# A change to a kernel

A Trainium2 kernel in raw Bass. Each change is traced through the code before it is run; then its result is given, and at the end why.

## The inputs

From the reference program:

~~~python
D_MODEL = 1024
BATCH = 1
SEQ = 256
DEPTH = 1
CHUNK = 64
Q_BLOCK = 128
EPS = 1e-6
CONV_WIDTH = D_MODEL
CONV_K = 3
N_HEADS = D_MODEL // 128
QK_NOPE = 128
QK_ROPE = 64
QK_HEAD = QK_NOPE + QK_ROPE
V_HEAD = D_MODEL // N_HEADS
Q_LORA = (3 * D_MODEL) // 8
KV_LORA = D_MODEL // 4
ROPE_BASE = 10000.0
COL_SIZES = (CONV_WIDTH, CONV_WIDTH, CONV_WIDTH, Q_LORA, KV_LORA, QK_ROPE, D_MODEL, D_MODEL)
D_IN_ALL = sum(COL_SIZES)
COL_SPLITS = tuple(int(v) for v in np.cumsum(COL_SIZES)[:-1])
N_GROUPS = 4
EXPERTS_PER_GROUP = 8
N_EXPERTS = N_GROUPS * EXPERTS_PER_GROUP
TOP_K = 2
D_EXPERT = D_MODEL // 4
kernel_name = 'hybrid_conv_mla_hmoe_block'
_drawn_inputs = setup_inputs
def setup_inputs(seed: int = 0) -> dict:
    key = jax.random.key(seed)
    ks = jax.random.split(key, 24)
    f32 = jnp.float32
    nrm = lambda k, shape, s: jax.random.normal(k, shape, f32) * s
    L = DEPTH
    x = jax.random.normal(ks[0], (BATCH, SEQ, D_MODEL), f32)
    c = jax.random.normal(ks[1], (BATCH, D_MODEL), f32)
    offsets = jax.random.randint(ks[2], (BATCH, 1), 0, 4096, dtype=jnp.int32)
    positions = (offsets + jnp.arange(SEQ, dtype=jnp.int32)[None, :]).astype(jnp.int32)
    return {
        'x': x,
        'c': c,
        'positions': positions,
        'w_ada': nrm(ks[3], (L, D_MODEL, 6 * D_MODEL), D_MODEL ** -0.5),
        'b_ada': nrm(ks[4], (L, 6 * D_MODEL), 0.01),
        'norm1_g': 1.0 + nrm(ks[5], (L, D_MODEL), 0.02),
        'w_in': nrm(ks[6], (L, D_MODEL, D_IN_ALL), D_MODEL ** -0.5),
        'conv_w': nrm(ks[7], (L, CONV_K, CONV_WIDTH), CONV_K ** -0.5),
        'q_a_norm_g': 1.0 + nrm(ks[8], (L, Q_LORA), 0.02),
        'w_q_b': nrm(ks[9], (L, Q_LORA, N_HEADS * QK_HEAD), Q_LORA ** -0.5),
        'kv_a_norm_g': 1.0 + nrm(ks[10], (L, KV_LORA), 0.02),
        'w_kv_b': nrm(ks[11], (L, KV_LORA, N_HEADS * (QK_NOPE + V_HEAD)), KV_LORA ** -0.5),
        'q_norm_g': 1.0 + nrm(ks[12], (L, QK_HEAD), 0.02),
        'k_norm_g': 1.0 + nrm(ks[13], (L, QK_HEAD), 0.02),
        'w_o': nrm(ks[14], (L, D_MODEL, D_MODEL), D_MODEL ** -0.5),
        'norm2_g': 1.0 + nrm(ks[15], (L, D_MODEL), 0.02),
        'w_router_group': nrm(ks[16], (L, D_MODEL, N_GROUPS), D_MODEL ** -0.5),
        'b_router_group': nrm(ks[17], (L, N_GROUPS), 0.01),
        'w_router_expert': nrm(ks[18], (L, D_MODEL, N_EXPERTS), D_MODEL ** -0.5),
        'b_router_expert': nrm(ks[19], (L, N_EXPERTS), 0.01),
        'w_exp_gate': nrm(ks[20], (L, N_GROUPS, EXPERTS_PER_GROUP, D_MODEL, D_EXPERT), D_MODEL ** -0.5),
        'w_exp_up': nrm(ks[21], (L, N_GROUPS, EXPERTS_PER_GROUP, D_MODEL, D_EXPERT), D_MODEL ** -0.5),
        'w_exp_down': nrm(ks[22], (L, N_GROUPS, EXPERTS_PER_GROUP, D_EXPERT, D_MODEL), D_EXPERT ** -0.5),
    }
def setup_inputs(seed=0):
    import zlib
    import numpy as np
    out = dict(_drawn_inputs(seed))
    spreads = {}
    factors = {'q_a_norm_g': 8.0,
     'kv_a_norm_g': 8.0,
     'q_norm_g': 8.0,
     'k_norm_g': 8.0,
     'b_router_group': 24.895,
     'b_router_expert': 19.973,
     'norm2_g': 4.406}
    for name, (base, spread) in spreads.items():
        noise = np.random.default_rng([zlib.crc32(name.encode()), seed]).standard_normal(out[name].shape)
        drawn = base * np.exp(spread * noise) if base else spread * noise
        out[name] = __import__('jax').numpy.asarray(drawn.astype(out[name].dtype))
    for name, factor in factors.items():
        out[name] = (out[name] * factor).astype(out[name].dtype)
    return out
~~~

## The kernel

This version passes the check below. Parts that the changes do not touch are left out, as marked.

~~~python
from contextlib import ExitStack
import concourse.bass as bass
from concourse import mybir
# ... lines 4 to 9 stand in the diff
PI = 3.14159265358979
P = 128
D = 1024
T = 256
KT = D // P
TT = T // P
HEADS = 8
NOPE, ROPE = 128, 64
QK = NOPE + ROPE
QL, KVL = 384, 256
GROUPS, PER_GROUP = 4, 8
EXPERTS = GROUPS * PER_GROUP
FF = 256
SLOTS = 2 * T
WIN = 32
EPS = 1e-6
LOW = -1.0e30
CHUNK = 64
# ... lines 28 to 34 stand in the diff
    for name, width in widths:
        out[name] = (at, width)
        at += width
# ... lines 38 to 40 left out
CONST, N_CONST = places(CONST_WIDTHS)
ADA_ITEMS, ADA_TILES = 12, 4
ADA_COLS = KT * ADA_TILES * P
# ... lines 44 to 58 left out
SPLIT, LAST = 6, 7
IN_ROUNDS = ROUNDS * LAST
CHUNK_COLS = 2048
# ... lines 62 to 73 stand in the diff
        def sb(name, shape, dt=F32):
            return ctx.enter_context(nc.sbuf_tensor(name, shape, dt))
        def sem(name):
            return ctx.enter_context(nc.semaphore(name))
        ps = ctx.enter_context(nc.psum_tensor("ps", [P, 8, 512], F32))
        wex = sb("wex", [P, BIG_COLS])
        ex_place = [wex[:, s * (GU_COLS + DOWN_COLS):(s + 1) * (GU_COLS + DOWN_COLS)] for s in range(OWN + 2)]
        last_gu = wex[:, (OWN + 2) * (GU_COLS + DOWN_COLS):(OWN + 2) * (GU_COLS + DOWN_COLS) + GU_COLS]
        conv_w = wex[:, CONV_AT:CONV_AT + CONV_COLS]
# ... lines 83 to 89 stand in the diff
        xT = sb("xT", [P, KT, T])
        act2 = sb("act2", [P, 2 * KT, T])
        hT = act2[:, 0:KT, :]
        merged = act2[:, KT:2 * KT, :]
        h2_rows = merged.rearrange("p (t a) n -> p t (a n)", t=TT)
        small = sb("small", [P, N_SMALL])
        const = sb("const", [P, N_CONST])
        ones = sb("ones", [P, P])
        eps_q = sb("eps_q", [P, 1])
# ... lines 99 to 109 stand in the diff
            a = work_at[0]
            work_at[0] += cols
            assert work_at[0] <= WORK
            return work[0:parts, a:a + cols]
        v_sb = piece(2 * P).rearrange("p (a b) -> p a b", a=2)
        scores = probs = piece(P + T)
        pT = piece(P + T)
# ... lines 117 to 125 stand in the diff
        q_lat = piece(3 * T).rearrange("p (k n) -> p k n", k=3)
        kv_lat = piece(2 * T).rearrange("p (k n) -> p k n", k=2)
        q_sq = piece(T)
        k_sq = piece(T)
        q_n = piece(T)
        q_x = merged[:, KT - 1, :]
        t_gate = piece(T)
# ... lines 133 to 142 stand in the diff
        sel_both = piece(4 * WIN).rearrange("p (c t n) -> p c t n", c=2, t=TT)
        rows_sb = piece(T)
        xw = piece(KT * WIN).rearrange("p (k n) -> p k n", k=KT)
# ... lines 146 to 154 stand in the diff
        lg = piece(72).rearrange("p (t n) -> p t n", t=TT)
        g_work = piece(4 * 8).rearrange("p (a t n) -> p a t n", a=4, t=TT)
        s_work = piece(24).rearrange("p (a t) -> p a t", a=12)
        slot_tok = piece(4).rearrange("p (c t) -> p c t", c=2)
        e_work = rows_sb[:, 0:128].rearrange("p (a t n) -> p a t n", a=2, t=TT)
        oh = comb_both[:, 0:192].rearrange("p (a t n) -> p a t n", a=3, t=TT)
# ... lines 161 to 169 stand in the diff
        split_head = act2[:, 0:KT, :].rearrange("p a n -> p (a n)")
        def place_gu(place, k):
            if place == SPLIT:
# ... lines 173 to 181 left out
        table = sb("table", [1, EXPERTS + 1], I32)
# ... lines 183 to 185 left out
        def co(name, parts=P):
            a, w = CONST[name]
            return const[0:parts, a:a + w]
        ident, before = co("ident"), co("before")
        gate_rows = sm("gate_rows")
# ... lines 191 to 202 left out
        dve_step = sem("dve_step")
# ... lines 204 to 213 left out
        kss_ready, qss_ready, swap_ready = sem("kss_ready"), sem("qss_ready"), sem("swap_ready")
        rk_sqrt, qs_sqrt, kq_ready = sem("rk_sqrt"), sem("qs_sqrt"), sem("kq_ready")
        zxc_ready, zx_copied, u_done = sem("zxc_ready"), sem("zx_copied"), sem("u_done")
        s_ready, max_ready, exp_done, p_ready = sem("s_ready"), sem("max_ready"), sem("exp_done"), sem("p_ready")
        zbg_ready, conv_gate_ready, y_done = sem("zbg_ready"), sem("conv_gate_ready"), sem("y_done")
# ... lines 219 to 222 left out
        part_ready, bias_ready, router_ready = sem("part_ready"), sem("bias_ready"), sem("router_ready")
        lgt_ready, lgt_copied, lg_ready, lg_done = sem("lgt_ready"), sem("lgt_copied"), sem("lg_ready"), sem("lg_done")
        h2r_ready, h2r_copied = sem("h2r_ready"), sem("h2r_copied")
# ... lines 226 to 240 stand in the diff
        def windows_before(eng, e):
            return eng.value_load(table[0:1, bass.ds(e, 1)], min_val=0, max_val=WINDOWS)
        @block.sync
        def _(sp):
# ... lines 245 to 284 left out
            sp.dma_start(ident, const_d[:, 0:P]).then_inc(ident_landed, 16)
# ... lines 286 to 304 left out
            def pair_load(j, i):
                sp.dma_start(ada_pair[i % 2], ada_d[4 + j][:, i * ADA_PAIR:(i + 1) * ADA_PAIR]).then_inc(pair_landed[i % 2], 16)
# ... lines 307 to 368 left out
            def next_expert(s, e, following):
                upto = windows_before(sp, e + 1)
                if e < LAST or e >= EXPERTS - EX_SLOTS - 8:
# ... lines 372 to 378 left out
            for e in range(EXPERTS - EX_SLOTS):
# ... lines 380 to 385 left out
        def _(pool):
            for h in range(HEADS):
                half = slice(ROPE * (h % 2), ROPE * (h % 2 + 1))
# ... lines 389 to 400 stand in the diff
                    rows = slice(c * T, (c + 1) * T)
                    nc.gpsimd.tensor_scalar(comb_both[:, rows], slot_row[:, rows], lane_now, None, ALU.is_equal).then_inc(comb_half, 1)
# ... lines 403 to 412 stand in the diff
            nc.scalar.activation(c_rep[:], sm("c").unsqueeze(2).broadcast_to([P, KT, WIN]), ACT.Silu).then_inc(c_ready, 1)
            nc.scalar.activation(c_col[:], sm("c"), ACT.Silu).then_inc(c_ready, 1)
            act.wait_ge(setup_done, 4)
            nc.scalar.activation(stat[:, 14:15], eps_1[:], ACT.Sqrt)
            act.wait_ge(x_landed, 16)
            for a in range(2):
                nc.scalar.activation(merged[:, 4 * a:4 * a + 4, :], xT[:, 4 * a:4 * a + 4, :], ACT.Square).then_inc(xsq_ready, 1)
            act.wait_ge(xss_ready, 1)
            nc.scalar.activation(rms[:, 0:T], ps[:, 3, T:2 * T], ACT.Sqrt, bias=eps_1[:], scale=1.0 / (WIN * D)).then_inc(r1_ready, 1)
            for n in range(4):
                act.wait_ge(ada_done, n + 1)
                nc.scalar.copy(merged[:, n, 0:P], ps[:, (0, 5)[n % 2], 0:P]).then_inc(ada_copied, 1)
# ... lines 425 to 428 left out
            nc.scalar.activation(merged[:, 0:2, :], ps[:, 1, :], ACT.Square)
            nc.scalar.activation(merged[:, 2:4, :], ps[:, 2, :], ACT.Square)
            nc.scalar.activation(merged[:, 4, :], ps[:, 4, 0:T], ACT.Square)
            nc.scalar.activation(k_rope_sq, ps[:, 4, T:2 * T], ACT.Square).then_inc(lat_sq_ready, 1)
            act.wait_ge(lat_ss_ready, 1)
            nc.scalar.activation(rms[:, 0:T], ps[:, 3, 0:T], ACT.Sqrt, bias=eps_1[:], scale=1.0 / QL)
            nc.scalar.activation(rms[:, T:2 * T], ps[:, 3, T:2 * T], ACT.Sqrt, bias=eps_1[:], scale=1.0 / KVL).then_inc(lat_rms_ready, 1)
            def conv_input(h):
                act.wait_ge(zxc_ready, h + 1)
                nc.scalar.copy(zx, ps[:, 5, 0:T]).then_inc(zx_copied, 1)
            def conv_gate(h):
                act.wait_ge(zbg_ready, h + 1)
                nc.scalar.activation(t_gate, ps[:, 6, T:2 * T], ACT.Tanh, scale=0.5).then_inc(conv_gate_ready, 1)
            conv_input(0)
            conv_gate(0)
            for h in range(HEADS):
                act.wait_ge(qk_ready, h + 1)
                nc.scalar.activation(q_sq, ps[:, 0, 0:T], ACT.Square)
                last = nc.scalar.activation(k_sq, ps[:, 0, T:2 * T], ACT.Square)
# ... lines 448 to 452 left out
                if h > 0:
                    act.wait_ge(merged_ready, h)
                nc.scalar.activation(m_gate, ps[:, 7, 0:T], ACT.Tanh, scale=0.5).then_inc(mla_gate_ready, 1)
# ... lines 456 to 462 stand in the diff
                    conv_input(h + 1)
                act.wait_ge(max_ready, h + 1)
                nc.scalar.activation(probs[:, 0:P], scores[:, 0:P], ACT.Exp, bias=stat[:, 6:7], scale=stat[:, 2:3], accum_out=stat[:, 8:9])
                nc.scalar.activation(probs[:, P:P + T], scores[:, P:P + T], ACT.Exp, bias=stat[:, 7:8], scale=stat[:, 3:4], accum_out=stat[:, 9:10]).then_inc(exp_done, 1)
                if h < GATE_HEAD:
                    act.wait_ge(ada_done, h + 5)
                    nc.scalar.copy(ada_rows, ps[:, 0, 0:P]).then_inc(ada_copied, 1)
                if h + 1 < HEADS:
                    conv_gate(h + 1)
                act.wait_ge(pT_ready, h + 1)
                nc.scalar.copy(pT, ps[:, 4, 0:P + T]).then_inc(pT_copied, 1)
            act.wait_ge(p_ready, HEADS)
            nc.scalar.activation(rs_tok[:, 0:1], eps_1[:], ACT.Sqrt)
            for a in range(4):
                act.wait_ge(x2_ready, a + 1)
                nc.scalar.activation(x2_sq[a], xT[:, 2 * a:2 * a + 2, :], ACT.Square).then_inc(x2sq_ready, 1)
            act.wait_ge(lgt_ready, 1)
            nc.scalar.copy(sq_sums, ps[:, 7, 0:T]).then_inc(sq_sums_copied, 1)
            act.wait_ge(lg_ready, 1)
            nc.scalar.activation(rs_tok, ps[:, 6, 0:128].rearrange("p (t n) -> p t n", t=TT)[:, :, 36], ACT.Sqrt, bias=eps_1[:], scale=1.0 / D).then_inc(rs_ready, 1)
            act.wait_ge(r2_ready, 1)
            for t in range(TT):
                for b in range(2):
                    act.wait_ge(h2r_ready, 1 + b)
                    nc.scalar.mul(h2_rows[:, t, b * 512:b * 512 + 512], ps[:, ROW_BANK[b][t], :], r_tok[:, t:t + 1]).then_inc(h2r_copied, 1)
            act.wait_ge(gdiff_ready, 1)
            for t in range(TT):
                last = nc.scalar.activation(g_work[:, 1, t, :], g_work[:, 1, t, :], ACT.Exp, scale=r_tok[:, t:t + 1])
            last.then_inc(gexp_ready, 1)
            act.wait_ge(ediff_ready, 1)
            for t in range(TT):
                last = nc.scalar.activation(s_work[:, 6, t:t + 1], s_work[:, 5, t:t + 1], ACT.Exp, scale=r_tok[:, t:t + 1])
# ... lines 495 to 502 stand in the diff
                nc.scalar.activation(silu_t, ps[:, 1, 0:2 * WIN], ACT.Silu).then_inc(silu_done, 1)
            for i in range(2):
                q = 2 * i + 1
                act.wait_ge(bank_done, q + 1)
                nc.scalar.copy(out_tiles[:, 2 * q:2 * q + 2, :], ps[:, 4 + q, :].rearrange("p (m n) -> p m n", m=2)).then_inc(out_odd, 1)
# ... lines 508 to 510 left out
        def _(pe):
            def mm(out, lhsT, rhs, start, stop, **kw):
                return nc.tensor.matmul(out, lhsT, rhs, start=start, stop=stop, **kw)
            def ada_item(items, out, depth):
                w = items.rearrange("p (k c) -> p k c", k=KT)
                for k in depth:
                    for q in range(4):
                        last = mm(out[q * WIN:(q + 1) * WIN, :], c_rep[:, k, :], w[:, k, q * P:(q + 1) * P], k == 0, k == KT - 1)
# ... lines 519 to 527 left out
            def ada_turn(n):
# ... lines 529 to 533 left out
                nc.tensor.transpose(ps[:, (6, 7)[n % 2], 0:P], merged[:, n, 0:P], ident).then_inc(ada_turned, 1)
# ... lines 535 to 554 left out
            mm(ps[:, 3, T:2 * T], ones[:], rope_t, True, True).then_inc(xss_ready, 1)
# ... lines 556 to 596 left out
            mm(ps[:, 0, 0:T], co("swap"), k_r, True, True).then_inc(kswap_ready, 1)
# ... lines 598 to 605 left out
            def attend(h):
                pe.wait_ge(pT_copied, h + 1)
                mm(ps[:, 2, T:2 * T], v_sb[:, 0, :], pT[:, 0:T], True, False)
                mm(ps[:, 2, T + P:2 * T], v_sb[:, 1, :], pT[:, T:T + P], False, True).then_inc(o_ready, 1)
# ... lines 610 to 632 left out
            for h in range(HEADS):
# ... lines 634 to 668 left out
                mm(ps[:, 3, 0:T], ones[:], k_sq, True, True).then_inc(kss_ready, 1)
                for t in range(TT):
                    last = mm(ps[:, 4, t:t + 1], q_sq[:, t * P:(t + 1) * P], ones[:, 0:1], True, True)
                last.then_inc(qss_ready, 1)
                if h % 2 == 0:
                    pe.wait_ge(qx_ready, h // 2 + 1)
                    mm(ps[:, 1, T:2 * T], co("swap"), q_x, True, True).then_inc(swap_ready, 1)
# ... lines 676 to 688 left out
                mm(ps[:, 3, P:P + T], q_r[rope, P:T], k_r[rope, :], False, True).then_inc(s_ready, 1)
# ... lines 690 to 697 left out
                if h < GATE_HEAD:
                    pe.wait_ge(ada_copied, h + 5)
                    nc.tensor.transpose(ps[:, 0, P:2 * P], ada_rows, ident).then_inc(ada_turned, 1)
# ... lines 701 to 714 left out
                nc.tensor.transpose(ps[:, 4, 2 * P:3 * P], probs[:, 2 * P:3 * P], ident).then_inc(pT_ready, 1)
# ... lines 716 to 745 left out
            for t in range(TT):
                mm(ps[:, 6, 64 * t:64 * t + 36], logits_t[:, t * P:(t + 1) * P], co("fold")[:, 0:36], True, True, skip_group_check=True)
            pe.wait_ge(sq_sums_copied, 1)
            for t in range(TT):
                last = mm(ps[:, 6, 64 * t + 36:64 * t + 37], sq_sums[:, t * P:(t + 1) * P], co("fold")[:, 36:37], False, True, skip_group_check=True)
            last.then_inc(lg_ready, 1)
            turn_x2(13)
            def open_with_residual(m):
                return mm(ps[:, 4 + m // 2, (m % 2) * T:(m % 2 + 1) * T], ident, xT[:, m, :], m % 2 == 0, True, skip_group_check=True)
            open_with_residual(2)
            pe.wait_ge(onehot_ready, 1)
            mm(ps[:, 1, 0:64], before, oh[:, 2].rearrange("p t n -> p (t n)"), True, False, skip_group_check=True)
            mm(ps[:, 1, 32:96].rearrange("p (a n) -> p a n", a=2), ones[:], oh[:, 2, 0, :].unsqueeze(1).broadcast_to([P, 2, EXPERTS]), False, False, skip_group_check=True)
            mm(ps[:, 1, 64:96], ones[:], oh[:, 2, 1, :], False, True, skip_group_check=True).then_inc(rank_ready, 1)
# ... lines 760 to 768 left out
            def spread(bank, columns):
                for c in range(2):
                    for t in range(TT):
                        last = mm(ps[:, bank, c * T + t * P:c * T + (t + 1) * P], columns[:, c, t:t + 1].broadcast_to([P, P]), ident, True, True)
                last.then_inc(spread_ready, 1)
            def gather(n):
                pe.wait_ge(sel_ready, n + 1)
                for t in range(TT):
                    for q in range(4):
                        last = mm(ps[q * WIN:(q + 1) * WIN, 3, 0:T], sel[:, t, :], h2_rows[:, t, q * T:(q + 1) * T], t == 0, t == TT - 1)
                last.then_inc(rows_ready, 1)
            def turn_rows(n):
                pe.wait_ge(rows_copied, n + 1)
# ... lines 782 to 789 stand in the diff
                for h in range(2):
                    for q in range(4):
                        last = combined_quarter(q, h)
                last.then_inc(combined, 1)
            bound_at, bound, bound_next = pe.alloc_register("bound_at"), pe.alloc_register("bound"), pe.alloc_register("bound_next")
            def passes():
                return pe.Fori(pe.snap(bound_at, min_val=0, max_val=WINDOWS), pe.snap(bound, min_val=1, max_val=WINDOWS))
# ... lines 797 to 799 left out
            def window(place, use, n, following):
# ... lines 801 to 803 left out
                for k in range(KT):
                    for q in range(4):
                        last = mm(ps[q * WIN:(q + 1) * WIN, 0, 0:P], xw[:, k, :], place_gu(place, k)[:, q * P:(q + 1) * P], k == 0, k == KT - 1)
                last.then_inc(gu_ready, 1)
                gather(n + 1)
                if following is not None:
                    pe.reg_load(bound_next, table[0:1, bass.ds(following, 1)])
                pe.wait_ge(gu_copied, n + 1)
                nc.tensor.transpose(ps[:, 1, 0:P], gu_sb, ident).then_inc(gu_turned, 1)
# ... lines 813 to 816 left out
                for f in range(2):
                    for q in range(4):
                        last = mm(ps[q * WIN:(q + 1) * WIN, 2, 0:T], act_t[:, f * WIN:(f + 1) * WIN], wdn[:, f, q, :], f == 0, f == 1)
                last.then_inc(down_ready, 1)
            gather(0)
            spread(1, slot_tok)
            pe.wait_ge(table_ready, 1)
            pe.reg_mov(bound_at, 0)
# ... lines 825 to 832 stand in the diff
                        window(s, i + 1, n, i * LAST + (s + 2))
                    next_bound()
            for e in range(IN_ROUNDS, EXPERTS):
                with passes() as n:
                    if e == IN_ROUNDS:
                        window(LAST, 1, n, e + 2)
                    else:
                        window(e - IN_ROUNDS - 1, ROUNDS + 1, n, e + 2 if e + 2 <= EXPERTS else None)
                next_bound()
            at = pe.snap(bound_at, min_val=1, max_val=WINDOWS)
            pe.wait_ge(y_copied, at + 1)
            pe.wait_ge(comb_ready, at + 1)
# ... lines 845 to 849 left out
        def _(dve):
# ... lines 851 to 854 left out
            def link(ins):
                chain[0] += 1
                ins.then_inc(dve_step, 1)
                dve.wait_ge(dve_step, step_value(chain[0]))
            v.memset(ones[:], 1.0).then_inc(setup_done, 1)
            v.memset(eps_1[:], EPS).then_inc(setup_done, 1)
            v.memset(eps_q[:], EPS * QK).then_inc(setup_done, 1)
# ... lines 862 to 865 left out
            def angles(out, quarter):
                link(v.tensor_scalar(out, posf, 1.0 / (2 * PI), quarter, ALU.mult, ALU.add))
                link(v.tensor_scalar(out, out, MAGIC, None, ALU.add))
                link(v.tensor_scalar(out, out, MAGIC, None, ALU.subtract))
# ... lines 870 to 905 left out
            v.tensor_scalar(k_r, ps[:, 4, T:2 * T], sm("gk_rope"), None, ALU.mult).then_inc(krope_ready, 1)
# ... lines 907 to 919 left out
            v.tensor_tensor(stat[:, 15:16], sm("gq_nope"), sm("gk_nope"), ALU.mult).then_inc(lat_norm_ready, 1)
# ... lines 921 to 928 left out
            def conv_gated(h):
                dve.wait_ge(conv_gate_ready, h + 1)
                link(v.scalar_tensor_tensor(conv_t, ps[:, 6, 0:T], 0.5, conv_t, ALU.mult, ALU.mult))
                v.scalar_tensor_tensor(merged[:, h, :], t_gate, 1.0, conv_t, ALU.add, ALU.mult).then_inc(y_done, 1)
            def merge(h):
# ... lines 934 to 937 left out
                v.scalar_tensor_tensor(merged[:, h, :], o_t, 0.5, merged[:, h, :], ALU.mult, ALU.add).then_inc(merged_ready, 1)
# ... lines 939 to 954 left out
            for h in range(HEADS):
# ... lines 956 to 961 left out
                link(v.tensor_scalar(q_n, ps[:, 0, 0:T], stat[:, 15:16], None, ALU.mult))
# ... lines 963 to 968 left out
                    dve.wait_ge(swap_ready, h // 2 + 1)
                    link(v.tensor_tensor(rope_t, sin_t, ps[:, 1, T:2 * T], ALU.mult))
                    link(v.tensor_tensor(q_r, q_r, rope_t, ALU.add))
# ... lines 972 to 979 stand in the diff
                    conv_taps(h + 1)
                else:
# ... lines 982 to 985 left out
                    v.tensor_tensor(w_router, w_router, a12[:, 1, :].unsqueeze(2).broadcast_to([P, KT, 36]), ALU.mult).then_inc(router_ready, 1)
                    v.tensor_tensor(turn_by, ident.unsqueeze(1).broadcast_to([P, KT, P]), a12[:, 1, :].unsqueeze(2).broadcast_to([P, KT, P]), ALU.mult).then_inc(router_ready, 1)
                dve.wait_ge(qs_sqrt, h + 1)
                v.reciprocal(stat[:, 2:4], stat[:, 0:2])
                dve.wait_ge(s_ready, h + 1)
                mask = co("mask")
                v.tensor_tensor_reduce(out=scores[:, 0:P], in0=ps[:, 3, 0:P], in1=mask[:, P:T], scale=1.0, scalar=2 * LOW,
                                       op0=ALU.add, op1=ALU.max, accum_out=stat[:, 4:5])
                link(v.tensor_tensor_reduce(out=scores[:, P:P + T], in0=ps[:, 3, P:P + T], in1=mask, scale=1.0, scalar=2 * LOW,
                                            op0=ALU.add, op1=ALU.max, accum_out=stat[:, 5:6]))
                v.scalar_tensor_tensor(stat[:, 6:8], stat[:, 4:6], -1.0, stat[:, 2:4], ALU.mult, ALU.mult).then_inc(max_ready, 1)
                dve.wait_ge(exp_done, h + 1)
                link(v.reciprocal(stat[:, 10:12], stat[:, 8:10]))
                link(v.tensor_scalar(probs[:, 0:P], probs[:, 0:P], stat[:, 10:11], None, ALU.mult))
                v.tensor_scalar(probs[:, P:P + T], probs[:, P:P + T], stat[:, 11:12], None, ALU.mult).then_inc(p_ready, 1)
                if h < GATE_HEAD:
                    dve.wait_ge(ada_turned, h + 5)
                    v.tensor_tensor(mod[:, 4 * h + 16:4 * h + 20], ps[:, 0, P:2 * P].rearrange("p (a c) -> p a c", c=WIN)[:, :, 0:1].rearrange("p a c -> p (a c)"),
                                    sm("b_ada", 4 * h + 16, 4), ALU.add).then_inc(mod_ready, 1)
                else:
                    dve.wait_ge(ada_done, h + 5)
                    rows = gate_rows[:, (h - GATE_HEAD) * P:(h - GATE_HEAD + 1) * P]
# ... lines 1008 to 1024 left out
            v.tensor_copy(slot_now, co("slot_no"))
            link(v.tensor_copy(lane_now, co("lane_no")))
            dve.wait_ge(lgt_ready, 1)
            v.tensor_copy(logits_t, ps[:, 5, 0:T]).then_inc(lgt_copied, 1)
            dve.wait_ge(rs_ready, 1)
            dve.wait_ge(bias_ready, 1)
            for t in range(TT):
                last = v.scalar_tensor_tensor(lg[:, t, :], sm("b_router"), rs_tok[:, t:t + 1], ps[:, 6, 64 * t:64 * t + 36], ALU.mult, ALU.add)
            last.then_inc(lg_done, 1)
            v.reciprocal(r_tok, rs_tok).then_inc(r2_ready, 1)
            dve.wait_ge(lg_done, 1)
            lg_g, lg_e = lg[:, :, 0:GROUPS], lg[:, :, GROUPS:]
            top, first, d_top, e_top = s_work[:, 0, :], s_work[:, 1, :], s_work[:, 5, :], s_work[:, 6, :]
            g_eq, g_no = g_work[:, 0], co("group_no")
            masked = e_work[:, 0]
            spare = e_work[:, 1].rearrange("p t n -> p (t n)")
            best = spare[:, 0:8 * TT].rearrange("p (t n) -> p t n", t=TT)
            best_at = spare[:, 8 * TT:16 * TT].bitcast(U32).rearrange("p (t n) -> p t n", t=TT)
            best_no = spare[:, 16 * TT:18 * TT].rearrange("p (c t) -> p c t", c=2)
            def first_of_max(values, top, eq, number, first):
                link(v.tensor_reduce(top, values, AX_X, ALU.max))
                for t in range(TT):
                    last = v.scalar_tensor_tensor(eq[:, t, :], values[:, t, :], top[:, t:t + 1], number, ALU.is_equal, ALU.mult)
# ... lines 1048 to 1050 left out
            v.tensor_tensor(g_work[:, 1], lg_g, top.unsqueeze(2).broadcast_to([P, TT, GROUPS]), ALU.subtract).then_inc(gdiff_ready, 1)
            link(v.tensor_tensor(g_work[:, 2], g_no.unsqueeze(1).broadcast_to([P, TT, GROUPS]), first.unsqueeze(2).broadcast_to([P, TT, GROUPS]), ALU.not_equal))
            link(v.scalar_tensor_tensor(masked.rearrange("p t (g e) -> p t g e", g=GROUPS), g_work[:, 2].unsqueeze(3).broadcast_to([P, TT, GROUPS, PER_GROUP]), LOW,
                                        lg_e.rearrange("p t (g e) -> p t g e", g=GROUPS), ALU.mult, ALU.add))
            for t in range(TT):
                last = v.max(best[:, t, :], masked[:, t, :])
            link(last)
            for t in range(TT):
                last = v.max_index(best_at[:, t, :], best[:, t, :], masked[:, t, :])
            link(last)
            link(v.tensor_copy(best_no, best_at[:, :, 0:2].rearrange("p t c -> p c t")))
# ... lines 1062 to 1068 stand in the diff
            link(v.tensor_scalar(windows, ps[:, 1, 64:96], 1.0, 1.0 / WIN, ALU.max, ALU.mult))
            link(v.tensor_scalar(windows, windows, 0.5 - 0.5 / WIN, MAGIC, ALU.add, ALU.add))
            link(v.tensor_tensor_scan(upto_e[:, 1:E1 + 1], co("less_magic"), windows, 0.0, ALU.add, ALU.add))
            link(v.scalar_tensor_tensor(slots, upto_e[:, 0:E1].unsqueeze(1).broadcast_to([P, TT, E1]), float(WIN), ps[:, 1, 0:64].rearrange("p (t n) -> p t n", t=TT), ALU.mult, ALU.add))
            link(v.tensor_tensor(slot_oh, oh[:, 0:2], slots.unsqueeze(1).broadcast_to([P, 2, TT, E1]), ALU.mult))
            link(v.tensor_reduce(slot_tok, slot_oh, AX_X, ALU.add))
            dve.sem_inc(slot_tok_ready, 1)
            def select(n):
                v.tensor_tensor(sel_both, slot_now.unsqueeze(1).unsqueeze(1).broadcast_to([P, 2, TT, WIN]), slot_tok.unsqueeze(3).broadcast_to([P, 2, TT, WIN]),
                                ALU.is_equal).then_inc(sel_pair, 1)
                dve.wait_ge(sel_pair, n * 2 + 1)
                v.tensor_tensor(sel, sel_both[:, 0], sel_both[:, 1], ALU.add).then_inc(sel_ready, 1)
                v.tensor_scalar(slot_now, slot_now, float(WIN), None, ALU.add).then_inc(sel_pair, 1)
# ... lines 1082 to 1087 stand in the diff
            link(v.scalar_tensor_tensor(s_work[:, 8, :], e_top, 1.0, s_work[:, 7, :], ALU.add, ALU.mult))
            link(v.reciprocal(s_work[:, 8, :], s_work[:, 8, :]))
            v.tensor_tensor(s_work[:, 9, :], s_work[:, 8, :], e_top, ALU.mult).then_inc(w_tok_ready, 1)
            dve.wait_ge(sel_pair, 2)
            xw_ps = ps[:, 0, P:3 * P].rearrange("p (h q n) -> p q h n", h=2, q=4)
            shift2 = mod[:, 24:32].rearrange("p (q h) -> p q h", h=2).unsqueeze(3).broadcast_to([P, 4, 2, WIN])
# ... lines 1094 to 1096 left out
            select(1)
            dve.wait_ge(rows_turned, 1)
            v.tensor_tensor(xw_v, xw_ps, shift2, ALU.add).then_inc(xw_ready, 1)
# ... lines 1100 to 1106 stand in the diff
                v.tensor_tensor(act_t, silu_t, ps[:, 1, 2 * WIN:4 * WIN], ALU.mult).then_inc(act_done, 1)
                dve.wait_ge(rows_turned, n + 2)
                v.tensor_tensor(xw_v, xw_ps, shift2, ALU.add).then_inc(xw_ready, 1)
                dve.wait_ge(sel_pair, n * 2 + 4)
# ... lines 1111 to 1117 stand in the diff
                v.tensor_copy(out_tiles[:, 2 * q:2 * q + 2, :], ps[:, 4 + q, :].rearrange("p (m n) -> p m n", m=2)).then_inc(out_even, 1)
def constants():
    import numpy as np
    c = np.zeros((P, N_CONST), np.float32)
    def put(name, a):
        at, w = CONST[name]
        c[0:a.shape[0], at:at + w] = a
    put("ident", np.eye(P, dtype=np.float32))
    r = np.arange(P)
    put("before", (r[:, None] < r[None, :]).astype(np.float32))
    swap = np.zeros((ROPE, ROPE), np.float32)
    h = ROPE // 2
    for m in range(h):
        swap[m + h, m] = -1.0
        swap[m, m + h] = 1.0
# ... lines 1133 to 1138 stand in the diff
    put("group_no", np.broadcast_to(np.arange(GROUPS, dtype=np.float32) - 100, (P, GROUPS)))
    fold = np.zeros((P, 37), np.float32)
    for n in range(GROUPS + EXPERTS):
        fold[n, n] = fold[P // 2 + n, n] = 1.0
    fold[0::WIN, 36] = 1.0
    put("fold", fold)
    put("less_magic", np.full((P, EXPERTS), -MAGIC, np.float32))
    inv = np.float32(10000.0) ** (-np.arange(0, ROPE, 2, dtype=np.float32) / np.float32(ROPE))
    put("inv_freq", np.concatenate([inv, inv, inv, inv]).astype(np.float32)[:, None])
    return c
def kernel(**inputs):
    import numpy as np
    import concourse.bacc as bacc
    from concourse.bass_utils import run_bass_kernel_spmd as run
    a = {k: np.asarray(v) for k, v in inputs.items()}
# ... lines 1154 to 1159 left out
    small = np.zeros((P, N_SMALL), np.float32)
    def put(name, x):
        at, w = SMALL[name]
        small[0:x.shape[0], at:at + w] = x
    gate_tiles = [2 * q + h for h in range(2) for q in range(4)]
    put("b_ada", cols(a["b_ada"][0]))
    gate_b = a["b_ada"][0][5 * D:].reshape(4, 2 * P)
    put("gate_rows", np.repeat(gate_b, WIN, axis=0))
    put("g1", cols(a["norm1_g"][0]))
    put("g2", cols(a["norm2_g"][0]))
    put("c", cols(a["c"][0]))
    put("g_qa", cols(a["q_a_norm_g"][0]))
    put("g_kva", cols(a["kv_a_norm_g"][0]))
    put("gq_nope", a["q_norm_g"][0, :NOPE, None])
    put("gk_nope", a["k_norm_g"][0, :NOPE, None])
    put("gq_rope", np.tile(a["q_norm_g"][0, NOPE:, None], (2, 1)))
    put("gk_rope", np.tile(a["k_norm_g"][0, NOPE:, None], (2, 1)))
    put("conv", a["conv_w"][0].reshape(3 * KT, P).T)
    put("b_router", np.broadcast_to(np.concatenate([a["b_router_group"][0], a["b_router_expert"][0]]), (P, 36)))
    put("w_router", kcols(np.concatenate([a["w_router_group"][0], a["w_router_expert"][0]], axis=1)))
# ... lines 1180 to 1183 left out
    lat = np.concatenate([w_in[:, lat0:rope0]] + [w_in[:, rope0:gc0]] * 2, axis=1)
    lat = lat.reshape(4, 2, P, LAT_TILES_ALL * P).transpose(0, 2, 1, 3).reshape(4, P, LAT_PART)
    mix = []
    for j in range(HEADS):
        parts = [tiles(w_in[:, o + j * P:o + (j + 1) * P], 1) for o in (0, 2 * D, D, gc0, gc0 + D)]
        parts.append(kcols(a["w_q_b"][0][:, j * QK:j * QK + NOPE]))
        parts.append(kcols(a["w_kv_b"][0][:, j * 256:(j + 1) * 256]))
        if j % 2 == 0:
            parts.append(kcols(np.concatenate([a["w_q_b"][0][:, i * QK + NOPE:(i + 1) * QK] for i in (j, j + 1)], axis=1)))
        mix.append(np.concatenate(parts, axis=1))
    wa = a["w_ada"][0]
    first = [np.concatenate([wa[:, n * 256:(n + 1) * 256], wa[:, D + n * 256:D + (n + 1) * 256]], axis=1) for n in range(4)]
    wa = np.concatenate([wa[:, 0:5 * D]] + [wa[:, 5 * D + m * P:5 * D + (m + 1) * P] for m in gate_tiles], axis=1)
    ada = np.stack([kcols(w) for w in first] + [kcols(wa[:, n * 512:(n + 1) * 512]) for n in range(4, ADA_ITEMS)])
    wo = a["w_o"][0]
    wo = np.concatenate([tiles(wo[0:EARLY * P], 8), tiles(wo[EARLY * P:], 8)], axis=1)
    gate = a["w_exp_gate"][0].reshape(EXPERTS, KT, P, FF)
    up = a["w_exp_up"][0].reshape(EXPERTS, KT, P, FF)
    gate_up = np.concatenate([gate, up], axis=3).transpose(0, 2, 1, 3).reshape(EXPERTS, P, -1)
    down = a["w_exp_down"][0].reshape(EXPERTS, FF // P, P, D).transpose(0, 2, 1, 3).reshape(EXPERTS, P, -1)
    arrays = {
        "xT": a["x"][0].T.reshape(KT, P, T).transpose(1, 0, 2),
        "pos": np.broadcast_to(a["positions"], (P, T)),
# ... lines 1207 to 1210 left out
        "mix_even": np.stack(mix[0::2]),
        "mix_odd": np.stack(mix[1::2]),
        "wo": wo,
# ... lines 1214 to 1220 stand in the diff
    r = run(nc, [arrays], core_ids=[0])
    y = np.asarray(r.results[0]["out_yT"]).transpose(0, 2, 1, 3)
    return np.ascontiguousarray(y.reshape(D, T).T).reshape(1, T, D)
~~~

## The check

Each version is built for the chip and then run in the instruction-level simulator with its race detector on. The run must end, and the outputs must be finite and agree with the reference within bounds. A version can fail by a data race, a semaphore race, a deadlock, NaN or inf, wrong values, a read of memory that it has not written, or a refusal by the build. The simulator fills memory that was never written with NaN and refuses most reads of bytes that still belong to an earlier tile. The race detector takes semaphore waits and drains, with what follows from them, as order. Queue order serves between TensorE's matmuls and transposes, except in the row-tile case below; on another engine it does not order a compute instruction's write after an earlier compute instruction's read, whatever the distance. It also counts as data races, when nothing orders them, two engines on one PSUM bank and 32-partition quadrant, reads included; two matmuls from different row tiles of one tiling mode into one bank and quadrant; and two Pool instructions in which different Q7 cores both read or both write the same 16 partitions, the cores being counted from each operand's start partition. A wait on an engine's compute instruction covers its earlier compute instructions. Most reads of SBUF or PSUM bytes last written under another tensor's name are refused, padding included.

## Change 1, to the kernel above

~~~diff
--- before.py
+++ after.py
@@ -4,6 +4,7 @@
 F32 = mybir.dt.float32
 I32 = mybir.dt.int32
 U32 = mybir.dt.uint32
+F32R = mybir.dt.float32r
 ACT = mybir.ActivationFunctionType
 ALU = mybir.AluOpType
 AX_X = mybir.AxisListType.X
@@ -28,7 +29,7 @@
 SMALL_WIDTHS = (("b_ada", 48), ("g1", KT), ("g2", KT), ("c", KT), ("g_qa", 3), ("g_kva", 2),
                 ("gq_nope", 1), ("gk_nope", 1), ("gq_rope", 1), ("gk_rope", 1), ("conv", 3 * KT),
                 ("b_router", 36), ("w_router", KT * 36), ("gate_rows", T))
-CONST_WIDTHS = (("ident", P), ("before", P), ("swap", P), ("slot_no", WIN), ("lane_no", 1), ("mask", T),
+CONST_WIDTHS = (("ident", P), ("before", P), ("swap", P), ("slot_no", WIN), ("window_mid", EXPERTS + 2 * T // WIN), ("lane_no", 1), ("mask", T),
                 ("group_no", GROUPS), ("less_magic", EXPERTS), ("fold", 37), ("inv_freq", 1))
 def places(widths):
     at, out = 0, {}
@@ -62,12 +63,12 @@
 CONV_AT = 16 * CHUNK_COLS
 ADA_AT = CONV_AT + CONV_COLS + SMALL_W_COLS
 ADA_PAIR = 2 * ADA_TILES * P
-BIG_COLS = ADA_AT + 2 * ADA_PAIR + ADA_TILES * P + P
+BIG_COLS = ADA_AT + 2 * ADA_PAIR + ADA_TILES * P
 WINDOWS = EXPERTS + SLOTS // WIN
 GATE_HEAD = HEADS - 2
 EARLY = HEADS - 2
 WO_EARLY = KT * EARLY * P
-WORK = 2219 + 2 * 2048
+WORK = 1552 + 2 * 2048
 MAGIC = 1.5 * 2.0 ** 23
 def block_kernel(nc, xT_d, pos_d, small_d, const_d, ada_d, lat_d, mix_even_d, mix_odd_d, wo_d, ex_d, out_d):
     with ExitStack() as ctx:
@@ -83,7 +84,6 @@
         small_w = wex[:, CONV_AT + CONV_COLS:ADA_AT]
         ada_pair = [wex[:, ADA_AT + i * ADA_PAIR:ADA_AT + (i + 1) * ADA_PAIR] for i in range(2)]
         ada_sum = wex[:, ADA_AT + 2 * ADA_PAIR:ADA_AT + 2 * ADA_PAIR + ADA_TILES * P]
-        ada_rows = wex[:, BIG_COLS - P:BIG_COLS]
         lat_w = [ex_place[n][:, GU_COLS:GU_COLS + LAT_PART] for n in range(4)]
         wo_early_w = wex[:, CONV_AT:CONV_AT + WO_EARLY]
         wo_late_w = wex[:, ADA_AT:ADA_AT + 2 * ADA_PAIR]
@@ -99,11 +99,14 @@
         eps_1 = sb("eps_1", [P, 1])
         c_col = sb("c_col", [P, KT])
         mod = sb("mod", [P, 48])
+        row_scale = sb("row_scale", [P, WINDOWS])
+        y_high, y_low, comb = (sb(n, [P, T], F32R) for n in ("y_high", "y_low", "comb"))
+        zeros = sb("zeros", [P, 1])
         a12 = sb("a12", [P, 2, KT])
         trig = sb("trig", [P, 4 * T])
         cos_t, sin_t = trig[:, 0:T], trig[:, T:2 * T]
         k_rot, k_rope_sq = trig[:, 2 * T:3 * T], trig[:, 3 * T:4 * T]
-        slot_row, weight_row = trig[:, 0:2 * T], trig[:, 2 * T:4 * T]
+        slot_row, y_full = trig[:, 0:2 * T], trig[:, 2 * T:3 * T]
         work = sb("work", [P, WORK])
         work_at = [0]
         def piece(cols, parts=P):
@@ -117,9 +120,7 @@
         zx = piece(T)
         m_gate = piece(T)
         stat = piece(16)
-        conv_t = piece(T)
         o_t = zx
-        u = piece(T + 2)
         c_rep = work[:, 256:256 + KT * WIN].rearrange("p (k n) -> p k n", k=KT)
         assert work_at[0] <= WORK - 2 * CHUNK_COLS
         work_at[0] = WORK - 2 * CHUNK_COLS
@@ -133,10 +134,11 @@
         q_r = piece(T)
         rope_t = piece(T)
         qr_sq = piece(T)
-        k_n = piece(T)
-        k_r = piece(T)
+        u = piece(T + 2)
+        ada_rows = piece(P)
         rms = piece(2 * T)
-        rk_s, rk = rms[:, 0:T], rms[:, T:2 * T]
+        k_n, k_r = k_sq, q_sq
+        rk, conv_t = rms[:, 0:T], rms[:, T:2 * T]
         posi, posf = q_n.bitcast(I32), k_r
         work_at[0] = 0
         sel = piece(TT * WIN).rearrange("p (t n) -> p t n", t=TT)
@@ -146,9 +148,7 @@
         gu_sb = piece(P)
         silu_t = piece(2 * WIN)
         act_t = piece(2 * WIN)
-        ycomb = piece(2 * T)
-        y_sb, comb = ycomb[:, 0:T], ycomb[:, T:2 * T]
-        comb_both = piece(2 * T)
+        comb_both = wex[:, BIG_COLS - 2 * T:]
         slot_now = piece(WIN)
         lane_now = piece(1)
         wins = piece(2 * EXPERTS + 1)
@@ -161,9 +161,11 @@
         slots = comb_both[:, 192:256].rearrange("p (t n) -> p t n", t=TT)
         slot_oh = comb_both[:, 256:384].rearrange("p (c t n) -> p c t n", c=2, t=TT)
         turn_by = trig.rearrange("p (k c) -> p k c", k=KT)
-        spare = wex[:, BIG_COLS - 2 * T:]
-        x2_sq = [p.rearrange("p (k n) -> p k n", k=2) for p in (spare, ycomb, comb_both, work[:, TT * WIN + 4 * WIN:TT * WIN + 4 * WIN + 2 * T])]
-        logits_t, sq_sums = spare[:, 0:T], spare[:, T:2 * T]
+        x2_sq = [merged[:, 2 * a:2 * a + 2, :] for a in range(4)]
+        logits_t, sq_sums = merged[:, 0, :], merged[:, 1, :]
+        lane_oh = comb_both[:, 0:4 * WIN].rearrange("p (a n) -> p a n", a=4)
+        win_oh = comb_both[:, 4 * WIN:4 * WIN + 4 * WINDOWS].rearrange("p (a n) -> p a n", a=4)
+        lane_of = comb_both[:, 2 * T - 4:2 * T].bitcast(I32)
         rs_tok, r_tok = s_work[:, 10, :], s_work[:, 11, :]
         assert work_at[0] <= WORK - 2 * CHUNK_COLS
         split_tail = work[:, WORK - 2 * CHUNK_COLS:]
@@ -226,15 +228,16 @@
         gdiff_ready, gexp_ready, ediff_ready, eexp_ready = sem("gdiff_ready"), sem("gexp_ready"), sem("ediff_ready"), sem("eexp_ready")
         onehot_ready, rank_ready, table_ready = sem("onehot_ready"), sem("rank_ready"), sem("table_ready")
         w_tok_ready, slot_tok_ready, spread_ready, spread_copied = sem("w_tok_ready"), sem("slot_tok_ready"), sem("spread_ready"), sem("spread_copied")
+        scale_in = sem("scale_in")
         sq_sums_copied = sem("sq_sums_copied")
         bank_done, residual_in = sem("bank_done"), sem("residual_in")
         ada_copied, ada_turned = sem("ada_copied"), sem("ada_turned")
         mod_ready = sem("mod_ready")
         xw_ready, gu_ready, gu_copied, gu_turned = sem("xw_ready"), sem("gu_ready"), sem("gu_copied"), sem("gu_turned")
         silu_done, act_done, down_ready = sem("silu_done"), sem("act_done"), sem("down_ready")
-        sel_pair, sel_ready, comb_half, comb_pair, comb_ready, pool_turn = (sem("sel_pair"), sem("sel_ready"), sem("comb_half"), sem("comb_pair"), sem("comb_ready"), sem("pool_turn"))
+        sel_pair, sel_ready, comb_half, comb_pair, comb_ready, pool_turn, pool_step = (sem("sel_pair"), sem("sel_ready"), sem("comb_half"), sem("comb_pair"), sem("comb_ready"), sem("pool_turn"), sem("pool_step"))
         rows_ready, rows_copied, rows_turned = sem("rows_ready"), sem("rows_copied"), sem("rows_turned")
-        y_copied, combined = sem("y_copied"), sem("combined")
+        y_step, y_copied, combined = sem("y_step"), sem("y_copied"), sem("combined")
         out_even, out_odd, out_stored = sem("out_even"), sem("out_odd"), sem("out_stored")
         ROW_BANK = ((0, 2), (3, 4))
         block = ctx.enter_context(nc.Block())
@@ -389,12 +392,18 @@
                 pool.wait_ge(sq_ready, h + 1)
                 nc.gpsimd.tensor_tensor(k_sq[0:ROPE, :], k_sq[0:ROPE, :], k_rope_sq[0:ROPE, :], ALU.add).then_inc(sq_joined, 1)
                 nc.gpsimd.tensor_tensor(q_sq[half, :], q_sq[half, :], qr_sq[half, :], ALU.add).then_inc(sq_joined, 1)
+            pool.wait_ge(slot_tok_ready, 1)
+            nc.gpsimd.tensor_tensor(win_oh, slot_tok.rearrange("p c t -> p (c t)").unsqueeze(2).broadcast_to([P, 4, WINDOWS]), co("window_mid").unsqueeze(1).broadcast_to([P, 4, WINDOWS]), ALU.subtract).then_inc(pool_step, 1)
+            pool.wait_ge(pool_step, 1)
+            nc.gpsimd.tensor_tensor(win_oh, win_oh, win_oh, ALU.mult).then_inc(pool_step, 1)
+            pool.wait_ge(pool_step, 2)
+            nc.gpsimd.tensor_scalar(win_oh, win_oh, float(WIN * WIN // 4), None, ALU.is_lt).then_inc(scale_in, 1)
             pool.wait_ge(spread_copied, 2)
             pool.sem_inc(comb_ready, 1)
             pool.sem_inc(comb_pair, 1)
             pool.wait_ge(table_ready, 1)
             with pool.Fori(0, windows_before(pool, EXPERTS)) as n:
-                pool.wait_ge(comb_pair, n * 2 + 1)
+                pool.wait_ge(comb_pair, n + 1)
                 pool.wait_ge(comb_ready, n + 1)
                 pool.sem_inc(pool_turn, 1)
                 for c in range(2):
@@ -403,10 +412,8 @@
                 pool.wait_ge(comb_half, n * 2 + 2)
                 pool.sem_inc(pool_turn, 1)
                 nc.gpsimd.tensor_scalar(lane_now, lane_now, float(WIN), None, ALU.add).then_inc(comb_pair, 1)
-                nc.gpsimd.tensor_tensor(comb_both, comb_both, weight_row, ALU.mult).then_inc(comb_pair, 1)
-                pool.wait_ge(comb_pair, n * 2 + 3)
                 pool.wait_ge(combined, n + 1)
-                nc.gpsimd.tensor_tensor(comb, comb_both[:, 0:T], comb_both[:, T:2 * T], ALU.add).then_inc(comb_ready, 1)
+                nc.gpsimd.tensor_tensor(comb[:], comb_both[:, 0:T], comb_both[:, T:2 * T], ALU.add).then_inc(comb_ready, 1)
         @block.scalar
         def _(act):
             act.wait_ge(small_landed, 16)
@@ -456,7 +463,7 @@
                 act.wait_ge(v_ready, h + 1)
                 nc.scalar.copy(v_sb, ps[:, 2, 0:2 * P].rearrange("p (a b) -> p a b", a=2)).then_inc(v_copied, 1)
                 act.wait_ge(kss_ready, h + 1)
-                nc.scalar.activation(rk_s, ps[:, 3, 0:T], ACT.Sqrt, bias=eps_1[:], scale=1.0 / QK).then_inc(rk_sqrt, 1)
+                nc.scalar.activation(rk, ps[:, 3, 0:T], ACT.Sqrt, bias=eps_1[:], scale=1.0 / QK).then_inc(rk_sqrt, 1)
                 act.wait_ge(qss_ready, h + 1)
                 nc.scalar.activation(stat[:, 0:2], ps[:, 4, 0:2], ACT.Sqrt, bias=eps_q[:], scale=1.0).then_inc(qs_sqrt, 1)
                 if h + 1 < HEADS:
@@ -495,8 +502,12 @@
             last.then_inc(eexp_ready, 1)
             act.wait_ge(spread_ready, 1)
             nc.scalar.copy(slot_row, ps[:, 1, :]).then_inc(spread_copied, 1)
+            act.wait_ge(w_tok_ready, 1)
+            act.wait_ge(scale_in, 2)
+            for a in range(4):
+                nc.scalar.mul(lane_oh[:, a, :], lane_oh[:, a, :], s_work[:, 8 + a // 2, a % 2:a % 2 + 1]).then_inc(scale_in, 1)
             act.wait_ge(spread_ready, 2)
-            nc.scalar.copy(weight_row, ps[:, 2, :]).then_inc(spread_copied, 1)
+            nc.scalar.copy(row_scale[P // 2:, :], ps[P // 2:, 2, 0:WINDOWS]).then_inc(spread_copied, 1)
             act.wait_ge(table_ready, 1)
             with act.Fori(0, windows_before(act, EXPERTS)) as n:
                 act.wait_ge(gu_turned, n + 1)
@@ -782,8 +793,10 @@
                 nc.tensor.transpose(ps[:, 0, P:2 * P], rows_sb[:, 0:P], ident)
                 nc.tensor.transpose(ps[:, 0, 2 * P:3 * P], rows_sb[:, P:T], ident).then_inc(rows_turned, 1)
             def combined_quarter(q, h):
-                return mm(ps[:, 4 + q, h * T:(h + 1) * T], y_sb[q * WIN:(q + 1) * WIN, h * P:(h + 1) * P], comb[q * WIN:(q + 1) * WIN, :],
-                          False, True, skip_group_check=True)
+                for y in (y_low, y_high):
+                    last = mm(ps[:, 4 + q, h * T:(h + 1) * T], y[q * WIN:(q + 1) * WIN, h * P:(h + 1) * P], comb[q * WIN:(q + 1) * WIN, :],
+                              False, True, skip_group_check=True)
+                return last
             def combine(n):
                 pe.wait_ge(y_copied, n + 1)
                 pe.wait_ge(comb_ready, n + 1)
@@ -825,8 +838,11 @@
             pe.reg_load(bound_next, table[0:1, 1:2])
             pe.reg_alu(bound, bound_next, 1, ALU.max)
             turn_rows(0)
-            pe.wait_ge(w_tok_ready, 1)
-            spread(2, s_work[:, 8:10, :])
+            pe.wait_ge(scale_in, 6)
+            for a in range(4):
+                for q in (2, 3):
+                    last = mm(ps[q * WIN:(q + 1) * WIN, 2, 0:WINDOWS], lane_oh[:, a, :], win_oh[:, a, :], a == 0, a == 3)
+            last.then_inc(spread_ready, 1)
             with nc.Fori(0, ROUNDS, engines=[pe.engine], head_slot={pe.engine: 0}) as i:
                 for s in range(LAST):
                     with passes() as n:
@@ -972,8 +988,9 @@
                 if h % 2 == 1:
                     ada_pair_step(h, 2)
                 dve.wait_ge(rk_sqrt, h + 1)
-                link(v.reciprocal(rk, rk_s))
+                link(v.reciprocal(rk, rk))
                 link(v.tensor_tensor(k_n, rk, ps[:, 0, T:2 * T], ALU.mult))
+                dve.wait_ge(qss_ready, h + 1)
                 v.tensor_tensor(k_r[rope, :], k_rot[rope, :], rk[rope, :], ALU.mult).then_inc(kq_ready, 1)
                 ada_pair_step(h, 3)
                 if h + 1 < HEADS:
@@ -1062,7 +1079,11 @@
             link(v.tensor_tensor(oh[:, 0:2], co("slot_no").unsqueeze(1).unsqueeze(1).broadcast_to([P, 2, TT, EXPERTS]), best_no.unsqueeze(3).broadcast_to([P, 2, TT, EXPERTS]), ALU.is_equal))
             v.tensor_tensor(oh[:, 2], oh[:, 0], oh[:, 1], ALU.add).then_inc(onehot_ready, 1)
             v.tensor_tensor(d_top, best[:, :, 1], best[:, :, 0], ALU.subtract).then_inc(ediff_ready, 1)
-            v.memset(ycomb, 0.0).then_inc(y_copied, 1)
+            v.memset(row_scale[0:P // 2, :], 1.0)
+            link(v.memset(zeros[:], 0.0))
+            for y in (y_high, y_low, comb):
+                last = v.tensor_copy(y[:], zeros[:].broadcast_to([P, T]))
+            last.then_inc(y_copied, 1)
             dve.wait_ge(rank_ready, 1)
             E1 = EXPERTS
             windows, upto_e = wins[:, E1 + 1:2 * E1 + 1], wins[:, 0:E1 + 1]
@@ -1082,6 +1103,9 @@
             select(0)
             link(v.tensor_copy(table[0:1, 0:EXPERTS + 1], upto_e[0:1, :]))
             dve.sem_inc(table_ready, 1)
+            link(v.tensor_copy(lane_of, slot_tok.rearrange("p c t -> p (c t)")))
+            link(v.tensor_scalar(lane_of, lane_of, WIN - 1, None, ALU.bitwise_and))
+            v.tensor_tensor(lane_oh, lane_of.unsqueeze(2).broadcast_to([P, 4, WIN]), co("slot_no").unsqueeze(1).broadcast_to([P, 4, WIN]), ALU.is_equal).then_inc(scale_in, 1)
             dve.wait_ge(gexp_ready, 1)
             link(v.tensor_reduce(s_work[:, 7, :], g_work[:, 1], AX_X, ALU.add))
             dve.wait_ge(eexp_ready, 1)
@@ -1100,7 +1124,7 @@
             dve.wait_ge(spread_copied, 2)
             with dve.Fori(0, windows_before(dve, EXPERTS)) as n:
                 dve.wait_ge(gu_ready, n + 1)
-                v.tensor_copy(gu_sb, ps[:, 0, 0:P]).then_inc(gu_copied, 1)
+                v.tensor_scalar(gu_sb, ps[:, 0, 0:P], row_scale[:, bass.ds(n, 1)], None, ALU.mult).then_inc(gu_copied, 1)
                 dve.wait_ge(rows_ready, n + 2)
                 v.tensor_copy(rows_sb, ps[:, 3, 0:T]).then_inc(rows_copied, 1)
                 dve.wait_ge(silu_done, n + 1)
@@ -1111,7 +1135,11 @@
                 select(n + 2)
                 dve.wait_ge(combined, n + 1)
                 dve.wait_ge(down_ready, n + 1)
-                v.tensor_tensor(y_sb, ps[:, 2, 0:T], gate_rows, ALU.mult).then_inc(y_copied, 1)
+                v.tensor_tensor(y_full, ps[:, 2, 0:T], gate_rows, ALU.mult).then_inc(y_step, 1)
+                dve.wait_ge(y_step, n * 2 + 1)
+                v.tensor_copy(y_high[:], y_full).then_inc(y_step, 1)
+                dve.wait_ge(y_step, n * 2 + 2)
+                v.tensor_tensor(y_low[:], y_full, y_high[:].bitcast(F32), ALU.subtract).then_inc(y_copied, 1)
             for i in range(2):
                 q = 2 * i
                 dve.wait_ge(bank_done, q + 1)
@@ -1133,6 +1161,7 @@
     put("swap", np.kron(np.eye(2, dtype=np.float32), swap))
     put("lane_no", (r % WIN).astype(np.float32)[:, None])
     put("slot_no", np.broadcast_to(np.arange(WIN, dtype=np.float32), (P, WIN)))
+    put("window_mid", np.broadcast_to(WIN * np.arange(WINDOWS, dtype=np.float32) + (WIN - 1) / 2, (P, WINDOWS)))
     mask = np.zeros((P, T), np.float32)
     mask[0:CHUNK, T - CHUNK:] = LOW
     put("mask", mask)
@@ -1214,7 +1243,7 @@
         "ex": np.concatenate([gate_up, down], axis=2),
     }
     arrays = {"in_" + k: np.ascontiguousarray(v) for k, v in arrays.items()}
-    nc = bacc.Bacc("TRN2", target_bir_lowering=False, num_devices=1, dynamic_dma_scratch_size=1024)
+    nc = bacc.Bacc("TRN2", target_bir_lowering=False, num_devices=1, dynamic_dma_scratch_size=512)
     aps = [nc.dram_tensor(k, v.shape, mybir.dt.from_np(v.dtype), kind="ExternalInput").ap() for k, v in arrays.items()]
     out = nc.dram_tensor("out_yT", (KT // 2, P, 2, T), F32, kind="ExternalOutput").ap()
     block_kernel(nc, *aps, out)
~~~

### Trace

1. The diff, in order:
   - `F32R`; const gains `window_mid`; `BIG_COLS` loses P columns; `WORK` becomes 1552 + 4096.
   - `ada_rows` leaves `wex`; `row_scale`, `y_high`, `y_low`, `comb`, `zeros` are new tensors; `weight_row` gives way to `y_full`.
   - `conv_t` and `u` leave the low part of `work`; `k_n`, `k_r` alias `k_sq`, `q_sq`; `rk` is in place, and `conv_t` takes the second half of `rms`.
   - `ycomb` is removed and `comb_both` moves to the end of `wex`; `x2_sq`, `logits_t`, `sq_sums` move to `merged`; `lane_oh`, `win_oh`, `lane_of` are new views.
   - Semaphores `scale_in`, `pool_step`, `y_step`. Pool builds `win_oh` and no longer multiplies by weights.
   - ACT scales `lane_oh` and copies `row_scale`; PE replaces the weight spread by matmuls with 32-partition outputs and combines low then high.
   - DVE waits for `qss_ready`, initialises the new tensors, builds `lane_oh`, scales `gu_sb`, splits y. Constants follow; DMA scratch is 512.

2. Low part of `work`, first phase. `v_sb` 0–256, `scores` 256–640, `pT` 640–1024, `zx` 1024–1280, `m_gate` 1280–1536, `stat` 1536–1552. This equals `WORK - 2 * CHUNK_COLS` = 1552, so the assert holds. `o_t = zx` is columns 1024–1280.

3. Tail of `work`. `q_lat` 768, `kv_lat` 512, then `q_sq`, `k_sq`, `q_n`, `t_gate` reach 2304. `q_r`, `rope_t`, `qr_sq` reach 3072, `u` 3330, `ada_rows` 3458, `rms` 3970. That is below 4096. `conv_t`'s last read is by the DVE instruction that reads `t_gate`, already in the tail. The loads' waits into this tail are left out, so nothing more is claimed.

4. Second phase, from `work_at[0] = 0`. `sel` 0–64, `sel_both` to 192, `rows_sb` to 448, `xw` to 704, `gu_sb` to 832, `silu_t` to 896, `act_t` to 960. Then `slot_now` 960–992, `lane_now` 992–993, `wins` 993–1058, `lg` 1058–1130, `g_work` 1130–1162, `s_work` 1162–1186, `slot_tok` 1186–1190. It fits in 1552. Before the change `ycomb` and `comb_both` put 1024 more columns in front, so `s_work` stood at 2186–2210, past `u`'s end at 2066. Now `lg`, `g_work`, `s_work` and `slot_tok` lie inside `zx`/`o_t`.

5. Who writes those bytes first? ACT, straight after its head loop:
   `act.wait_ge(p_ready, HEADS)`
   `nc.scalar.activation(rs_tok[:, 0:1], eps_1[:], ACT.Sqrt)`.
   `rs_tok` is `s_work[:, 10, :]`, columns 1162 + 20 = 1182 and 1183. The write hits column 1182, which is column 158 of `o_t`, on all 128 partitions.

6. Is DVE finished with `o_t` by then? On head 0 ACT's later `conv_input(1)` is a matter of waits inside the loop; the question here is the last head. At h = 7 DVE increments `p_ready` to 8 after normalising `probs`. PE transposes `probs`, ACT waits `pT_ready` 8 and does `nc.scalar.copy(pT, ps[:, 4, 0:P + T]).then_inc(pT_copied, 1)`. PE's `attend(7)` waits `pt_copied` 8, multiplies into bank 2 and increments `o_ready`. Only from that result can `merge(7)` run: `v.scalar_tensor_tensor(merged[:, h, :], o_t, 0.5, merged[:, h, :], ALU.mult, ALU.add).then_inc(merged_ready, 1)`. The line filling `o_t` is left out, but the printed instruction reads all 256 columns of it.

7. The semaphore's name in step 6 is `pT_copied`. Its increment is on ACT's copy, which stands before the Sqrt, so a wait for it covers the copy and not the Sqrt. ACT in turn waits on `p_ready` 8 only, which DVE reaches before `merge(7)`. ACT's `merged_ready` wait inside the loop is for `h`, hence at most 7, and covers `merge(6)`. Thus neither direction is ordered between ACT's write of column 1182 and DVE's read in `merge(7)`. The first later ACT wait that DVE's tail feeds, `x2_ready`, comes after the Sqrt.

8. Does the old code share this? There the same instruction wrote column 2206, where no first-phase tile of the low part lay. The overlap is new. The write stores about 0.001, so a late DVE read would also take a wrong value in one token column.

9. `k_n = k_sq`: DVE writes after `rk_sqrt`, which follows `kss_ready`, so PE has read `k_sq`. `k_r = q_sq`: the added `dve.wait_ge(qss_ready, h + 1)` follows PE's reads of `q_sq`. In-place `rk` is a linked reciprocal. These hold on the printed lines.

10. `lane_oh` is at `comb_both` 0–128. `win_oh` has 4 × 48 = 192 columns, 128–320. `lane_of` is at 508–512. `slot_oh` is at 256–384 and does overlap `win_oh`; its last read is the linked `tensor_reduce`, ahead of `dve.sem_inc(slot_tok_ready, 1)`, for which Pool waits. `scale_in` counts Pool 1, DVE 1, then ACT 4: ACT waits 2 and PE waits 6, both totals requiring all contributors. ACT's `w_tok_ready` wait covers the weights.

11. `row_scale`: DVE fills partitions 0–63, ACT 64–127 before `spread_copied` reaches 2, which DVE awaits before the loop. The new matmuls write quadrants 2 and 3 of bank 2, and ACT copies the same 64 partitions after `spread_ready` 2. No unwritten read appears there.

12. Window loop. With n = 0, `y_step` is 1 then 2; with n = 1 it is 3 then 4; with n = 47 it is 95 then 96, matching `n * 2 + 1` and `n * 2 + 2`. `comb_pair` starts at 1 and gains one per trip, matching `n + 1`. The F32R tiles are written by rounding compute instructions. `combined` guards their overwrite.

13. The moved control tiles decide the forecast. ACT's Sqrt warm-up into `rs_tok` lands inside `o_t`, while DVE still has `merge(7)` to run with no wait between them. This occurs on every schedule as an unordered pair, before router and expert work. A data race is expected first.

Verdict before the run: it fails with a data race (chance of passing: 4 in 100).

### Result

The version failed with a data race.

~~~text
RaceCondition: Single-core race (core 0)
WRITE(work) without proper synchronization with prior op WRITE(work) which is Activation instruction #117, but this WRITE is only synchronized with Activation instructions through #116.
Prior Instruction I-825 : ACT Activation wait:S[p_ready]>=8 out=[dt.float32@work_set+1182:[[5648, 128], [1, 1]]] in=[dt.float32@eps_1_set:[[1, 128], [1, 1]], 0, 1, 0] func=ActivationFunctionType.Sqrt 
Current Instruction I-3809 : DVE TensorScalarPtr wait:S[y_done]>=8 out=[dt.float32@work_set+1024:[[5648, 128], [1, 256]]] in=[dt.float32@work_set+1280:[[5648, 128], [1, 256]], 1, dt.float32@ps_set+1280:[[4096, 128], [1, 256]]] op0=AluOpType.add reverse0=False op1=AluOpType.mult reverse1=False apply_transpose=False is_tensor_scalar_addr=False is_scalar_tensor_tensor=True is_tensor_tensor_scan=False negate_second_output=False  update:S[dve_step]++1
~~~

## Trying a fix

Steps 4 to 7 found this fault. I-825 is the ACT Sqrt at `work+1182`; I-3809 is DVE's write of `o_t`, columns 1024 to 1279, just before `merge(7)` reads it. ACT must wait for the eighth `merged_ready`, which covers both.

~~~diff
--- before.py
+++ after.py
@@ -480,4 +480,5 @@
                 nc.scalar.copy(pT, ps[:, 4, 0:P + T]).then_inc(pT_copied, 1)
             act.wait_ge(p_ready, HEADS)
+            act.wait_ge(merged_ready, HEADS)
             nc.scalar.activation(rs_tok[:, 0:1], eps_1[:], ACT.Sqrt)
             for a in range(4):
~~~

The final `merged_ready` comes after DVE's write and read of `o_t`, so the Sqrt is ordered behind both. No deadlock is expected: `merge(7)` needs ACT's gate and `pT` copy, and both stand before the new wait. The semaphore should reach 8 with one increment per head. Left-out waits on the moved tail, `merged` and `wex` tiles could still hide a second race; that is the main risk. Chance of passing: 77 in 100.

The patched version passed the check.

The run confirms that ordering the Sqrt behind `merge(7)` clears the race and deadlocks nothing; the patched version was not run on a chip. It cures the fault and gives up the warm-up's overlap with that merge. "ACT must wait" is too strong: `stat[:, 14:15]`, which the earlier warm-up writes, lies outside `o_t`. One increment per head rests partly on left-out calls of `merge`.

## Why change 1 failed

Two engines' accesses to the same bytes, one of them a write, need a wait or what follows from one; this comes from the check. Before the change these lines needed no such wait, because `ycomb` and `comb_both`, laid out before `s_work` in the second phase, put the warm-up's target at column 2206, away from `o_t`.

A chip could be harmed: engines run independently, and the Trainium skill's ScalarE page gives about 2.7 µs for a table-set switch, so a late Sqrt could put 0.001 into one `o_t` column before `merge(7)` reads it (not run).

The trace in hindsight. The forecast was right. Steps 4 to 7 decided it, and they hold on the substance. Step 6's `pt_copied` should read `pT_copied`, as step 7 corrects. Step 6 rested on the left-out line that fills `o_t`; the message now shows it as an instruction that reads PSUM bank 2. The trace named the later read in `merge(7)`, while the checker stopped at the earlier write. Steps 10 to 12 reached no verdict in the failing run; the patched version keeps the lines they describe and passes, which supports them in the simulator but tests none of them alone.

To carry over. When scratch pieces of a two-phase arena are removed or moved, recompute where every later piece lands, and check even dummy writes such as a table warm-up against first-phase tiles that another engine still uses.
